# A change to a kernel

A Trainium2 kernel in raw Bass. Each change is traced through the code before it is run; then its result is given, and at the end why.

## The inputs

From the reference program:

~~~python
D_MODEL = 1024
BATCH = 1
SEQ = 256
DEPTH = 2
N_MIXERS = 2
Q_BLOCK = 128
ROPE_THETA = 10000.0
NORM_EPS = 1e-6
DIFF_HEAD_DIM = 64
DIFF_HEADS = D_MODEL // (2 * DIFF_HEAD_DIM)
DIFF_QK_WIDTH = DIFF_HEADS * 2 * DIFF_HEAD_DIM
DIFF_V_DIM = 2 * DIFF_HEAD_DIM
DIFF_V_WIDTH = DIFF_HEADS * DIFF_V_DIM
MLA_NOPE = 128
MLA_ROPE = 64
MLA_QK_DIM = MLA_NOPE + MLA_ROPE
MLA_V = 128
MLA_HEADS = D_MODEL // MLA_V
MLA_Q_LORA = 3 * D_MODEL // 8
MLA_KV_LORA = D_MODEL // 4
MLA_A_WIDTH = MLA_Q_LORA + MLA_KV_LORA + MLA_ROPE
N_GROUPS = 8
EXPERTS_PER_GROUP = 8
N_EXPERTS = N_GROUPS * EXPERTS_PER_GROUP
TOP_K = 2
EXPERT_FF = D_MODEL // 4
DEPTH_2 = 1
HEAD_DIM = 64
N_HEADS_SWA = D_MODEL // (2 * HEAD_DIM)
N_KV_SWA = max(1, N_HEADS_SWA // 4)
N_HEADS_FOX = D_MODEL // (2 * HEAD_DIM)
WINDOW = 128
BLOCK = 128
D_FF = ((8 * D_MODEL // 3 + 127) // 128) * 128
CONV_WIDTH = 3
EPS = 1e-6
NEG = -1e30
Q_A = N_HEADS_SWA * HEAD_DIM
KV_A = N_KV_SWA * HEAD_DIM
F_B = N_HEADS_FOX
def setup_inputs(seed=0):
    out = dict(first_inputs(seed))
    for name, value in second_inputs(seed + 1).items():
        if name != "x":
            out[name + "_2"] = value
    return out
def setup_inputs(seed=0):
    import zlib
    import numpy as np
    out = dict(_drawn_inputs(seed))
    spreads = {}
    factors = {'diff_lambda_k2': 4.106,
     'mla_q_a_norm': 5.603,
     'mla_kv_a_norm': 2.992,
     'mla_q_norm': 7.694,
     'mla_k_norm': 5.313,
     'moe_b_group': 3.882,
     'moe_b_expert': 3.93,
     'b_ada_2': 3.371,
     'g_attn_2': 7.717,
     'b_f_2': 3.42,
     'sinks_2': 170.309,
     'g_mlp_2': 4.803,
     'conv_b_2': 8.0}
    for name, (base, spread) in spreads.items():
        noise = np.random.default_rng([zlib.crc32(name.encode()), seed]).standard_normal(out[name].shape)
        drawn = base * np.exp(spread * noise) if base else spread * noise
        out[name] = __import__('jax').numpy.asarray(drawn.astype(out[name].dtype))
    for name, factor in factors.items():
        out[name] = (out[name] * factor).astype(out[name].dtype)
    return out
~~~

## The kernel

This version passes the check below. Parts that the changes do not touch are left out, as marked.

~~~python
import math
from contextlib import ExitStack
import numpy as np
import concourse.bass as bass
from concourse import mybir
ALU = mybir.AluOpType
ACT = mybir.ActivationFunctionType
F32 = mybir.dt.float32
I32 = mybir.dt.int32
AX = mybir.AxisListType.X
P = 128
S = 256
TT = S // P
D = 1024
DC = D // P
EPS = 1e-6
NEG = -1e30
FAR = -NEG
NB = 512
RING = 12
UNIT = 2048
# ... lines 22 to 25 left out
PER = 4
# ... lines 27 to 37 left out
HEADS = 8
ROT = 64
MLA_Q, MLA_KV, MLA_QK, NOPE = 384, 256, 192, 128
DFF = 2816
LAMBDA_INIT = 0.8 - 0.6 * math.exp(0.0)
WINDOW = 128
# ... lines 44 to 46 left out
    def __init__(self, experts, cap):
        self.experts, self.cap, self.step = experts, cap, experts * (cap + 1)
PAIR, QUAD = Kind(2, CAP), Kind(4, NARROW)
# ... lines 50 to 53 left out
    rows = [j // k.cap * (k.cap + 1) + j % k.cap for k in (PAIR, QUAD)]
# ... lines 55 to 74 left out
    diagonal, earlier = np.where(k <= q, q - k, FAR), np.where(q + P - k < WINDOW, q + P - k, FAR)
    dist = np.concatenate([diagonal, earlier, diagonal], 1)
    before = (np.arange(P)[:, None] < np.arange(P)[None, :]).astype(np.float32)
# ... lines 78 to 82 left out
def build(nc, t, out):
    with ExitStack() as ctx:
        def sb(name, shape, dt=F32):
            return ctx.enter_context(nc.sbuf_tensor(name, shape, dt))
        class Signal:
            def __init__(self, handle, base=0):
                self.sem, self.base = handle, base
# ... lines 90 to 94 left out
        def shared(kind, total):
            if kind not in counted_up:
                counted_up[kind] = [ctx.enter_context(nc.semaphore(kind)), 0]
            signal = Signal(*counted_up[kind])
            counted_up[kind][1] += total
            return signal
        X = sb("X", [P, TT, D])
# ... lines 102 to 104 left out
        A = sb("A", [P, 8192])
# ... lines 106 to 114 left out
        ident, ones, before = at["ident"], at["ones"], at["before"]
# ... lines 116 to 121 left out
        gains2 = sb("gains2", [P, 2, DC])
# ... lines 123 to 128 left out
        cond_c = small[:, 44:52]
# ... lines 130 to 138 left out
        modc = sb("modc", [P, 4, DC])
        eb = pT[:, 0:2 * FF].rearrange("p (b n) -> p b n", b=2)
        modrow = sb("modrow", [P, NB])
# ... lines 142 to 144 left out
        bank = [ctx.enter_context(nc.psum_tensor(f"bank{i}", [P, NB], F32)) for i in range(8)]
        mod_dram = nc.dram_tensor("mod_scratch", (6 * D,), F32, kind="Internal").ap()
        loaded = sem("loaded")
        unit_full = [sem(f"unit_full{i}") for i in range(RING + EXTRA)]
        unit_done = sem("unit_done")
        dve_step, pool_step = sem("dve_step"), sem("pool_step")
        class Steps:
            def __init__(self, signal):
                self.count_sem, self.n, self.eng = signal, 0, None
            def done(self, ins):
                self.n += 1
                ins.then_inc(self.count_sem.sem, 1)
                self.eng.wait_ge(*self.count_sem(self.n))
# ... lines 158 to 171 stand in the diff
            first = [RING + 2, RING + 3, RING, RING + 1] + from_ring[0:11] + [RING + 4, RING + 5, RING + 6, from_ring[11]]
# ... lines 173 to 177 left out
        def slot(u):
            s = units[u][2]
            if s < RING:
                return ring[:, s, :]
            s -= RING
            return BC[:, s * UNIT:(s + 1) * UNIT] if s < IN_BC else A[:, (s - IN_BC) * UNIT:(s - IN_BC + 1) * UNIT]
# ... lines 184 to 190 stand in the diff
        class Stage:
            tensor = vector = scalar = gpsimd = sync = staticmethod(lambda eng: None)
        def norm_stage(tile_ready, gain, shift=None, extra=(), late_root=False):
# ... lines 194 to 293 left out
        def keep_warm(pe, b, width, times=1):
            for _ in range(times):
                nc.tensor.matmul(bank[b][:, 0:width], ident, konst[:, P:P + width], start=True, stop=True)
        class OutStage:
            def __init__(self, blocks, add_to, heads_norm=None, gain=None):
                self.blocks, self.add_to, self.heads_norm, self.gain = blocks, add_to, heads_norm, gain
                self.summed, self.added = shared("block_summed", 2), shared("block_added", 2 * TT)
                self.turned = shared("turn_done", 4)
                self.out_v, self.out_a = shared("turn_out_v", TT), shared("turn_out_a", TT)
# ... lines 303 to 337 left out
            def product(self, pe, n):
                for u, view, cn, _ in self.blocks[n][1]:
# ... lines 340 to 345 left out
                    i.then_inc(unit_done.sem, 1)
            def add(self, dve, tt, n):
# ... lines 348 to 354 stand in the diff
            def tensor(self, pe, i, heads_ready):
                if self.heads_norm:
                    if i == HEADS - 1:
                        self.turn_heads(pe, 0, 0, heads_ready)
                    if i == HEADS + 2:
                        self.turn_heads(pe, 0, 1, heads_ready)
                    counts = (2, 2, 0, 2, 2, 2, 1, 1)
                else:
                    if i == HEADS:
                        self.turn_heads(pe, 0, 0, heads_ready)
                        self.turn_heads(pe, 0, 1, heads_ready)
                    counts = (0, 2, 2, 2, 2, 2, 2, 2)
                if i >= HEADS:
                    self.pieces(pe, sum(counts[:i - HEADS]), sum(counts[:i - HEADS + 1]))
                if i == 2 * HEADS - 1:
                    self.turn_heads(pe, 1, 0, heads_ready)
                    self.left = sum(counts)
# ... lines 372 to 374 left out
            def scalar(self, act, i):
                if i == (HEADS - 1 if self.heads_norm else HEADS):
                    self.evac_heads(act, 0, 0)
                if i == 2 * HEADS - 1:
                    self.evac_heads(act, 1, 0)
            def vector(self, dve, i):
                if self.heads_norm:
                    if i in (HEADS - 2, 2 * HEADS - 2):
                        self.heads_norm(dve, i // HEADS, 0)
                    if i == HEADS + 1:
                        self.heads_norm(dve, 0, 1)
                if i == (HEADS + 2 if self.heads_norm else HEADS):
                    self.evac_heads(dve, 0, 1)
                if i == 2 * HEADS - 1:
                    self.add(dve, 0, 0)
# ... lines 390 to 393 left out
        def project_stage(name, ready, lhs, blocks, evac, fold=None, sbanks=(0, 1, 2, 3), turn_next=None, parted=None,
# ... lines 395 to 399 left out
            def last_unit(n):
                return blocks[n][1][-1][0]
            def tensor(pe):
                for n, (w, parts) in enumerate(blocks):
                    if n >= 2:
                        pe.wait_ge(*copied(2 * (n - 1)))
                    total = sum(p[2] for p in parts)
                    for tiles in ([(0,), (1,)] if n == 0 else [(0, 1)]):
                        if n == 0 and not column:
                            ready(pe, tiles[0])
                        seen = 0
                        for u, view, cn, keep in parts:
                            split = parted if parted and n == 0 and tiles[0] == 0 and seen == 0 else None
                            if split:
                                pe.wait_ge(*split(16))
                            else:
                                unit_here(pe, u)
                            for tt in tiles:
                                for c in range(cn):
                                    if split and c == cn // 2:
                                        unit_here(pe, u)
                                    if n == 0 and column:
                                        column(pe, tt, seen + c)
                                    if turn_next and n == 0 and tt == 0 and seen + c == total - 2:
                                        turn_next(pe)
                                    i = nc.tensor.matmul(ps(n, tt)[:, 0:w], lhs(seen + c, tt), view(slot(u))[:, c, :],
                                                         start=(seen + c == 0), stop=(seen + c == total - 1))
                            seen += cn
                            if tiles[-1] == 1:
                                i.then_inc((unit_done if not keep else kept[0]).sem, 1)
            kept = [sem(name + "_kept")] if any(p[3] for b in blocks for p in b[1]) else [None]
# ... lines 431 to 436 left out
            def block_ready(eng, n):
# ... lines 438 to 444 stand in the diff
                    for tt in range(TT):
                        evac(eng, n, tt, ps(n, tt)[:, 0:w]).then_inc(copied.sem, 1)
                    if fold:
                        fold(eng, n)
            st.tensor, st.drain, st.copied = tensor, drain, copied
            return st
        def square_units(w, ncols, order="(p c)", kc=DC, per=4, col0=0, nb=NB):
            src = w.rearrange("(p c) n -> p c n", c=kc) if order == "(p c)" else w.rearrange("(c p) n -> p c n", p=P)
            blocks = []
            for n0 in range(0, ncols, nb):
                wd = min(nb, ncols - n0)
                parts = []
                for c0 in range(0, kc, per):
                    cn = min(per, kc - c0)
                    def view(a, wd=wd, cn=cn):
                        return a[:, 0:cn * wd].rearrange("p (c n) -> p c n", c=cn)
                    u = plan(view, src[:, c0:c0 + cn, col0 + n0:col0 + n0 + wd])
# ... lines 462 to 468 stand in the diff
            turned, out_v, out_a = (shared("turn_done", len(fills)), shared("turn_out_v", by_scalar.count(False)),
# ... lines 470 to 472 left out
# ... lines 473 to 478 stand in the diff
                        fill_ready(pe, f)
                    for k, (src, w, dst, scale) in enumerate(fill):
                        for tt in range(TT):
                            i = nc.tensor.transpose(bank[bank0 + f % 2][0:w, k * S + tt * P:k * S + (tt + 1) * P],
                                                    src(tt), ident)
                    i.then_inc(turned.sem, 1)
# ... lines 485 to 500 left out
            def vector(dve):
                evac(dve, False)
            def scalar(act):
                evac(act, True)
            def done(eng):
                eng.wait_ge(*out_v(by_scalar.count(False)))
                eng.wait_ge(*out_a(by_scalar.count(True)))
# ... lines 508 to 510 left out
        def attention_stage(name, ready, heads, scale, bias, out, filler=None, mix=False, sink=0, squares=None,
# ... lines 512 to 530 left out
            def tensor(pe):
# ... lines 532 to 554 left out
                def sum_v(i):
                    tt, h, w = place(i)
                    pe.wait_ge(*copied(i + 1))
                    if i >= 1:
                        pe.wait_ge(*stored(i))
# ... lines 560 to 566 left out
# ... lines 567 to 582 stand in the diff
# ... lines 583 to 585 left out
            def heads_out(eng, tt, g):
                if heads_ready:
                    heads_ready(eng, tt, g)
                else:
                    eng.wait_ge(*stored(HEADS * tt + 4 * g + 4))
# ... lines 591 to 648 left out
            def scalar(act):
# ... lines 650 to 661 left out
                def copy(i):
# ... lines 663 to 666 left out
                    nc.scalar.activation(turned_p[:, i % 3, 0:outs * w], turn_bank[:, 0:outs * w],
                                         ACT.Copy).then_inc(copied.sem, 1)
                exps(0)
                exps(1)
                for i in range(items):
# ... lines 672 to 679 stand in the diff
                        act.wait_ge(*stored(i))
                        squares(act, i - 1)
                    out.scalar(act, i)
                if squares:
                    act.wait_ge(*stored(items))
                    squares(act, items - 1)
            def done(eng):
                eng.wait_ge(*stored(items))
# ... lines 688 to 729 left out
        first = sem("first")
# ... lines 731 to 802 left out
        def rope_vector(dve):
            for n in range(4):
                for tt in range(TT):
# ... lines 806 to 811 left out
                    t1 = rot1[:, 0, :].rearrange("p (g d) -> p g d", d=ROT)
                    t2 = rot1[:, 1, :].rearrange("p (g d) -> p g d", d=ROT)
                    rotate(dve, x, None, ROT, 8, n // 2, tt, t1, t2)
# ... lines 815 to 821 stand in the diff
# ... lines 822 to 825 left out
        jobs = []
# ... lines 827 to 829 left out
        def t1_ready(pe):
# ... lines 831 to 874 stand in the diff
# ... lines 875 to 878 left out
        def a1_ready(pe):
            t1.ready(pe)
            pe.wait_ge(*set_up(1))
            pe.wait_ge(*p1.copied(12))
# ... lines 883 to 907 left out
        o1 = OutStage(square_units(t["diff_w_out"][0], D, order="(c p)"), add_x, sub_norm, subln)
# ... lines 909 to 915 stand in the diff
# ... lines 916 to 935 left out
# ... lines 936 to 941 stand in the diff
# ... lines 942 to 985 left out
            def first_of(dst, values, top):
# ... lines 987 to 989 left out
# ... lines 990 to 998 stand in the diff
                block(2, 24, PAIR, PAIR)
                block(3, 30, PAIR, QUAD)
# ... lines 1001 to 1006 stand in the diff
# ... lines 1007 to 1011 left out
# ... lines 1012 to 1024 stand in the diff
# ... lines 1025 to 1027 left out
                for tt in range(TT):
# ... lines 1029 to 1035 stand in the diff
                        for tt in range(TT):
# ... lines 1037 to 1073 left out
                def block(b, m, kind, following, i=None):
# ... lines 1075 to 1081 left out
                    for part in range(2):
                        for q in range(n):
                            here(u0 + part * n + q)
                        next(g).then_inc(unit_done.sem, n)
                    if i is not None or b > 0:
                        share_out(b - 1)
                        last = add_rows(i is None and b == 1)
# ... lines 1089 to 1095 stand in the diff
                                         stop=True).then_inc(replicated.sem, 1)
# ... lines 1097 to 1107 left out
                    next(g).then_inc(unit_done.sem, n)
# ... lines 1109 to 1113 left out
                for k in range(2):
# ... lines 1115 to 1121 stand in the diff
                        block(i * PER + (4 + j), 36 + 12 * j, QUAD, QUAD, i)
# ... lines 1123 to 1358 left out
            def scalar(act):
# ... lines 1360 to 1373 left out
                def copy_hidden(rows):
                    return nc.scalar.activation(hidT[:, :, 0:rows],
                                                HID[:, 0:2 * P].rearrange("p (c n) -> p c n", c=2)[:, :, 0:rows], ACT.Copy)
# ... lines 1377 to 1384 stand in the diff
                        tokens(b + 1)
                    act.wait_ge(*after_down(m, kind))
                    nc.scalar.activation(yrow[:, NB:D], SIDE[1][:, :], ACT.Copy).then_inc(rows_a.sem, 1)
# ... lines 1388 to 1400 left out
            def sync(sp):
# ... lines 1402 to 1409 stand in the diff
                    n = kind.experts
# ... lines 1411 to 1417 left out
                def load_fixed(m):
                    expert, part = m // 12 * PER + m % PER, m % 12 // PER
                    load(m, (gate_w, up_w, down_w)[part], expert)
# ... lines 1421 to 1432 stand in the diff
                sp.wait_ge(*ordered(1))
# ... lines 1434 to 1445 left out
                pool.dma_start(tables, later["experts"]).then_inc(table_in.sem, 16)
# ... lines 1447 to 1460 left out
                eng.wait_ge(*added(2 * (tt + 1)))
# ... lines 1462 to 1468 stand in the diff
        def a1_left(eng):
            a1.ready(eng)
# ... lines 1471 to 1477 stand in the diff
# ... lines 1478 to 1504 left out
        q_l = A[:, 0:3072].rearrange("p (t h d) -> p t h d", t=TT, h=HEADS)
# ... lines 1506 to 1511 left out
        def copy_kv(eng, n, tt, ps):
# ... lines 1513 to 1516 left out
            return nc.scalar.activation(v_l[:, tt, 2 * n:2 * n + 2, :], kv[:, :, NOPE:], ACT.Copy, scale=r)
# ... lines 1518 to 1523 stand in the diff
# ... lines 1524 to 1527 left out
        def q_left(pe, tt):
            pe.wait_ge(*pq.copied(8))
# ... lines 1530 to 1545 left out
        pkv = project_stage("pkv", q_left, lambda c, tt: cT[:, 3 + c, tt * P:(tt + 1) * P], kv_blocks, copy_kv,
                            lambda act, n: heads_scalar(act, (8 + 2 * n, 9 + 2 * n)))
# ... lines 1548 to 1554 left out
        def heads_vector(dve):
# ... lines 1556 to 1561 stand in the diff
# ... lines 1562 to 1580 left out
        def l_turn(name, x, k, **how):
            jobs = []
            for h in range(HEADS):
# ... lines 1584 to 1590 stand in the diff
            pool.wait_ge(*n2.rooted(TT))
            nc.gpsimd.memset(BC[ROT:P, 16 * S:32 * S], 0.0).then_inc(pe_zeroed.sem, 1)
        def l_turned(pe):
# ... lines 1594 to 1633 stand in the diff
# ... lines 1634 to 1636 left out
        def z_unit(col):
            return plan(wide_unit, in_src[:, :, col:col + 2 * P])
        z_blocks = square_units(t["w_in_2"], 264, col0=VB + 2 * P)
        z_blocks.append((2 * P, [(z_unit(VB), wide_unit, DC, False)]))
        kv_unit = z_unit(KA)
# ... lines 1642 to 1645 left out
        pz = project_stage("pz", n3.tile, hT_lhs, z_blocks, copy_z, turn_next=lambda pe: n3.turn(pe, 1),
# ... lines 1647 to 1653 stand in the diff
# ... lines 1654 to 1674 left out
        class ForgetKeys:
            def tensor(self, pe, i):
                if i < 4:
# ... lines 1678 to 1688 stand in the diff
                    channels_evac(dve, 6)
            def keys_ready(self, pe, h):
                if h == SWA_PAIRS:
                    z_left(pe, 5)
                if h == SWA_PAIRS + 2:
# ... lines 1694 to 1700 stand in the diff
# ... lines 1701 to 1724 left out
        def forget_vector(dve):
            dve.wait_ge(*pz.copied(2))
            dv.done(nc.vector.tensor_tensor(f_raw, z[:, :, FB:FB + HEADS],
                                            f_bias.unsqueeze(1).broadcast_to([P, TT, HEADS]), ALU.add))
# ... lines 1729 to 1743 stand in the diff
# ... lines 1744 to 1820 left out
            pool.dma_start(gate_bias[k], t["b_ada_2"][m * D:(m + 1) * D].partition_broadcast(P)).then_inc(gate_in[k].sem, 16)
# ... lines 1822 to 1831 left out
# ... lines 1832 to 1838 stand in the diff
        down_src = t["w_down_2"].rearrange("(c p) n -> p c n", p=P)
        up_units = [[plan(lambda a: a.rearrange("p (c n) -> p c n", c=DC), up_src[:, :, c0 + j * 256:c0 + (j + 1) * 256])
# ... lines 1841 to 1908 left out
        def mlp_scalar(act):
# ... lines 1910 to 1916 stand in the diff
# ... lines 1917 to 1990 left out
        def _(pool):
# ... lines 1992 to 2003 left out
# ... lines 2004 to 2009 stand in the diff
        @block.scalar
        def _(act):
# ... lines 2012 to 2024 left out
# ... lines 2025 to 2030 stand in the diff
# ... lines 2031 to 2033 left out
            forget_scalar(act)
            for f in (1, 3):
                channels_evac(act, f)
            a3.scalar(act)
            close_scalar(act, n4)
            mlp_scalar(act)
            last_scalar(act)
        @block.vector
        def _(dve):
            dv.eng = dve
            nc.vector.memset(pT[:, 0:NB], 0.0).then_inc(cleared.sem, 1)
# ... lines 2045 to 2050 left out
            close_vector_late(dve, o1, m1.norm)
# ... lines 2052 to 2057 stand in the diff
            a2.vector(dve)
            close_vector_late(dve, o2, m2.norm)
            m2.vector(dve)
            close_vector_ahead(dve, m2, n3)
# ... lines 2062 to 2067 stand in the diff
        def _(pe):
# ... lines 2069 to 2089 left out
            m2.tensor(pe)
# ... lines 2091 to 2096 stand in the diff
INPUTS = ["x", "attn_norm", "ffn_norm", "diff_w_in", "diff_q_norm", "diff_k_norm", "diff_lambda_q1",
# ... lines 2098 to 2118 left out
~~~

## The check

Each version is built for the chip and then run in the instruction-level simulator with its race detector on. The run must end, and the outputs must be finite and agree with the reference within bounds. A version can fail by a data race, a semaphore race, a deadlock, NaN or inf, wrong values, a read of memory that it has not written, or a refusal by the build. The simulator fills memory that was never written with NaN and refuses most reads of bytes that still belong to an earlier tile.

## Change 1, to the kernel above

~~~diff
--- before.py
+++ after.py
@@ -158,14 +158,18 @@
         dv, po = Steps(dve_step), Steps(pool_step)
         units = []
         cursor, filled, held = [0], [0] * (RING + EXTRA), [None] * (RING + EXTRA)
-        def take(s, view=None, src=None):
+        multiplied = []
+        def take(s, view=None, src=None, spread=None):
             filled[s] += 1
             units.append((view, src, s, filled[s], held[s]))
-            held[s] = len(units) - 1
-            return held[s]
-        def plan(view, src):
+            multiplied.append((multiplied[-1] if multiplied else 0) + (spread is None))
+            held[s] = unit_done(multiplied[-1]) if spread is None else spread
+            return len(units) - 1
+        def plan(view, src, spread=None):
             cursor[0] += 1
-            return take((cursor[0] - 1) % RING, view, src)
+            return take((cursor[0] - 1) % RING, view, src, spread)
+        def done_with(u):
+            return unit_done(multiplied[u])
         def plan_experts():
             base = len(units)
             from_ring = [(cursor[0] + k) % RING for k in range(RING)]
@@ -184,7 +188,7 @@
         def load_unit(sp, u):
             view, src, s, nth, earlier = units[u]
             if earlier is not None:
-                sp.wait_ge(*unit_done(earlier + 1))
+                sp.wait_ge(*earlier)
             sp.dma_start(view(slot(u)), src).then_inc(unit_full[s].sem, 16)
         def unit_here(pe, u):
             pe.wait_ge(*unit_full[units[u][2]](16 * units[u][3]))
@@ -348,7 +352,7 @@
                 if tt == 0:
                     dve.wait_ge(*self.summed(n + 1))
                 else:
-                    dve.wait_ge(*unit_done(self.blocks[n][1][-1][0] + 1))
+                    dve.wait_ge(*done_with(self.blocks[n][1][-1][0]))
                 self.add_to(tt, n, bank[2 * (1 - tt) + n][:, :]).then_inc(self.added.sem, 1)
             def ready(self, eng, tt):
                 eng.wait_ge(*self.added(2 * (tt + 1)))
@@ -438,7 +442,7 @@
                 if n in kept_of:
                     eng.wait_ge(*kept[0](kept_of[n]))
                 else:
-                    eng.wait_ge(*unit_done(last_unit(n) + 1))
+                    eng.wait_ge(*done_with(last_unit(n)))
             def drain(eng):
                 for n, (w, parts) in enumerate(blocks):
                     block_ready(eng, n)
@@ -462,7 +466,7 @@
                     parts.append((u, view, cn, False))
                 blocks.append((wd, parts))
             return blocks
-        def turn_stage(name, ready, jobs, scalar_only=False, fill_ready=None, bank0=4):
+        def turn_stage(name, ready, jobs, scalar_only=False, fill_ready=None, bank0=4, between=None):
             st = Stage()
             fills = [jobs[i:i + 2] for i in range(0, len(jobs), 2)]
             by_scalar = [scalar_only or f % 2 == 1 for f in range(len(fills))]
@@ -473,6 +477,8 @@
             def tensor(pe):
                 ready(pe)
                 for f, fill in enumerate(fills):
+                    if between:
+                        between(pe, f)
                     if f >= 2:
                         left(pe, f - 2)
                     if fill_ready:
@@ -567,16 +573,14 @@
                 for i in range(ahead):
                     score(i)
                 if filler:
-                    filler.tensor(pe, 0)
+                    filler.tensor(pe, DC - 1, DC)
                 if beside:
                     beside.tensor(pe, 0)
                 for i in range(items):
                     turn(i)
                     if i + ahead < items:
                         score(i + ahead)
-                    if filler and i + 1 < HEADS:
-                        filler.tensor(pe, i + 1)
-                    if filler and i == HEADS + 2:
+                    if filler and i == HEADS + 1:
                         filler.bank_read(pe)
                     if beside:
                         beside.tensor(pe, i + 1)
@@ -672,8 +676,8 @@
                     copy(i)
                     if i + 2 < items:
                         exps(i + 2)
-                    if filler and i < HEADS:
-                        filler.scalar(act, i)
+                    if filler and i == 0:
+                        filler.scalar(act)
                     if beside:
                         beside.scalar(act, i)
                     if squares and i >= 1:
@@ -815,7 +819,10 @@
                     dve.wait_ge(*p1_rs(j + 1))
                     r = stat[:, 80 + 8 * (j % 2):88 + 8 * (j % 2)].unsqueeze(2).broadcast_to([P, 8, ROT])
                     dv.done(nc.vector.tensor_tensor(x, t1, r, ALU.mult))
+                    if j == 5:
+                        cond1.vector(dve, 2)
             nc.vector.tensor_copy(stat[:, 8:9], stat[:, 64:65]).then_inc(p1_qk.sem, 1)
+            cond1.vector(dve, DC - 2)
         def rope_gpsimd(pool):
             for j in range(8):
                 pool.wait_ge(*p1_ss(j + 1))
@@ -831,44 +838,54 @@
             pe.wait_ge(*p1_qk(1))
         t1 = turn_stage("t1", t1_ready, jobs)
         class Conditioning:
-            def __init__(self, g0, g1, heads, at_bank):
-                self.bank = bank[at_bank]
+            def __init__(self, g, at_bank, spread=DC):
+                self.g, self.bank, self.units, self.spread = g, bank[at_bank], [], spread
+                self.copied, self.stored = shared("mod_copied", 1), shared("mod_stored", 16)
+                self.formed, self.n = shared("mod_formed", spread), 0
+            def plan(self, n):
                 w = t["w_ada_2"].rearrange("(p c) n -> p c n", c=DC)
-                total = g1 - g0
-                self.jobs = [[] for _ in range(heads)]
-                self.copied = shared("mod_copied", total)
-                self.stored = shared("mod_stored", 16 * total)
-                self.total, self.g0 = total, g0
-                for k in range(total * DC):
-                    g, c = g0 + k // DC, k % DC
-                    u = plan(lambda a: a, w[:, c, g * UNIT:(g + 1) * UNIT])
-                    self.jobs[k * heads // (total * DC)].append((g, c, u))
-            def tensor(self, pe, h):
-                for g, c, u in self.jobs[h]:
-                    if c == 0 and g > self.g0:
-                        pe.wait_ge(*self.copied(g - self.g0))
-                    unit_here(pe, u)
+                for c in range(len(self.units), len(self.units) + n):
+                    self.units.append(plan(lambda a: a, w[:, c, self.g * UNIT:(self.g + 1) * UNIT],
+                                           self.formed(c + 2) if c < self.spread - 1 else None))
+            def vector(self, dve, n):
+                for c in range(self.n, self.n + n):
+                    u = self.units[c]
+                    unit_here(dve, u)
+                    if c == 0:
+                        i = nc.vector.tensor_scalar(slot(u), slot(u), cond_c[:, 0:1], None, ALU.mult)
+                    else:
+                        dve.wait_ge(*self.formed(c))
+                        i = nc.vector.scalar_tensor_tensor(out=slot(u), in0=slot(u), scalar=cond_c[:, c:c + 1],
+                                                           in1=slot(self.units[c - 1]), op0=ALU.mult, op1=ALU.add)
+                    i.then_inc(self.formed.sem, 1)
+                self.n += n
+            def tensor(self, pe, first, last):
+                for c in range(first, last):
+                    u = self.units[c]
+                    if c == self.spread - 1:
+                        pe.wait_ge(*self.formed(self.spread))
+                        rows = ones[:, 0:32]
+                    else:
+                        unit_here(pe, u)
+                        rows = cond_c[:, c:c + 1].broadcast_to([P, 32])
                     for q in range(4):
-                        i = nc.tensor.matmul(self.bank[32 * q:32 * q + 32, :], cond_c[:, c:c + 1].broadcast_to([P, 32]),
-                                             slot(u)[:, q * NB:(q + 1) * NB], start=(c == 0), stop=(c == DC - 1))
+                        i = nc.tensor.matmul(self.bank[32 * q:32 * q + 32, :], rows, slot(u)[:, q * NB:(q + 1) * NB],
+                                             start=(c == self.spread - 1), stop=(c == DC - 1))
                     i.then_inc(unit_done.sem, 1)
-            def scalar(self, act, h):
-                for g, c, u in self.jobs[h]:
-                    if c < DC - 1:
-                        continue
-                    j = g - self.g0
-                    act.wait_ge(*unit_done(u + 1))
-                    if g > 0:
-                        act.wait_ge(*self.stored(16 * j))
-                    nc.scalar.activation(modrow[:, :], self.bank[:, :], ACT.Copy).then_inc(self.copied.sem, 1)
-                    act.wait_ge(*self.copied(j + 1))
-                    act.dma_start(mod_dram[g * UNIT:(g + 1) * UNIT].rearrange("(q n) -> q n", q=4),
-                                  modrow[0:P:32, :]).then_inc(self.stored.sem, 16)
+            def scalar(self, act):
+                act.wait_ge(*done_with(self.units[-1]))
+                if self.g > 0:
+                    act.wait_ge(*self.stored(0))
+                nc.scalar.activation(modrow[:, :], self.bank[:, :], ACT.Copy).then_inc(self.copied.sem, 1)
+                act.wait_ge(*self.copied(1))
+                act.dma_start(mod_dram[self.g * UNIT:(self.g + 1) * UNIT].rearrange("(q n) -> q n", q=4),
+                              modrow[0:P:32, :]).then_inc(self.stored.sem, 16)
             def bank_read(self, eng):
-                eng.wait_ge(*self.copied(self.total))
+                eng.wait_ge(*self.copied(1))
             def ready(self, eng):
-                eng.wait_ge(*self.stored(16 * self.total))
-        cond1 = Conditioning(0, 1, HEADS, 3)
+                eng.wait_ge(*self.stored(16))
+        cond1, cond2, cond3 = Conditioning(0, 3), Conditioning(1, 3, 6), Conditioning(2, 3)
+        cond1.plan(DC)
         def diff_head(h):
             def part(m):
                 a, b = m * ROT, (m + 1) * ROT
@@ -909,7 +926,7 @@
         a1 = attention_stage("a1", a1_ready, [diff_head(h) for h in range(HEADS)], ROT ** -0.5, causal_bias, o1,
                              filler=cond1, mix=True, squares=sub_squares,
                              heads_ready=lambda eng, tt, g: eng.wait_ge(*n_out(2 * tt + g + 1)))
-        def moe(layer, name, x_ready, x_free, rows_free, slots_free, filler, after_norm=None,
+        def moe(layer, name, x_ready, x_free, rows_free, slots_free, early, after_norm=None,
                 last_vector=None):
             st = Stage()
             nrm = norm_stage(x_ready, gains[:, 1, layer, :], late_root=True)
@@ -936,6 +953,7 @@
             f_v, f_diagonal, f_replicated = sem(name + "_f_v"), sem(name + "_f_diagonal"), sem(name + "_f_replicated")
             gate_w, up_w, down_w = (t["moe_w_gate"][layer], t["moe_w_up"][layer], t["moe_w_down"][layer])
             base = plan_experts()
+            base_done = multiplied[base] - 1
             hot = A[:, 4096:4352].rearrange("p (t n) -> p t n", t=TT)
             share = A[:, 4352:4608]
             share_2 = A[:, 4608:4864]
@@ -990,9 +1008,9 @@
                 dv.done(nc.vector.scalar_tensor_tensor(out=dst, in0=seen, scalar=1.0, in1=equal,
                                                        op0=ALU.is_equal, op1=ALU.mult))
             def after_gates(m, kind):
-                return unit_done(m + (base + 2 * kind.experts))
+                return unit_done(m + (base_done + 2 * kind.experts))
             def after_down(m, kind):
-                return unit_done(m + (base + 3 * kind.experts))
+                return unit_done(m + (base_done + 3 * kind.experts))
             def first_blocks(block):
                 block(0, 0, QUAD, QUAD)
                 block(1, 12, QUAD, PAIR)
@@ -1001,6 +1019,8 @@
             def first_col(b):
                 return (0, QUAD.step, PAIR_COL, PAIR_COL + PAIR.step)[b] if b < 4 else QUAD_COL + (b - 4) * QUAD.step
             def tensor(pe):
+                def stand_in(times):
+                    keep_warm(pe, 1, NB, times)
                 pe.wait_ge(*table_in(48))
                 def logit(tt, c):
                     return nc.tensor.matmul(LOGITS[:, tt * 72:(tt + 1) * 72], hT_lhs(c, tt), router_w[:, c, :],
@@ -1012,13 +1032,11 @@
                 for c in range(DC // 2, DC):
                     nrm.column(pe, 0, c)
                     logit(0, c)
-                filler.tensor(pe, 0)
                 for c in range(DC):
                     nrm.column(pe, 1, c)
                     i = logit(1, c)
                 i.then_inc(logits.sem, 1)
-                for k in range(1, 6):
-                    filler.tensor(pe, k)
+                stand_in(4)
                 pe.wait_ge(*picked(1))
                 nc.tensor.matmul(COUNTS[:, 0:E], before, both[:, 0, :], start=True, stop=True)
                 nc.tensor.matmul(COUNTS[:, E:2 * E], ones, both[:, 0, :], start=True, stop=False)
@@ -1029,7 +1047,6 @@
                     i = nc.tensor.matmul(TOTALS[0:E, E:E + 8], both[:, tt, :], ones[:, 0:8], start=(tt == 0),
                                          stop=(tt == TT - 1))
                 i.then_inc(counted.sem, 1)
-                filler.tensor(pe, 6)
                 def gather(b):
                     pe.wait_ge(*one_hot(b + 1))
                     for c in range(DC):
@@ -1089,7 +1106,6 @@
                         if following is None:
                             last.then_inc(last_share.sem, 1)
                     if i is None and b == 0:
-                        filler.bank_read(pe)
                         pe.wait_ge(*diagonal(1))
                         nc.tensor.matmul(bank[0][:, :], ones, col_diag.rearrange("p k t s -> p (k t s)"), start=True, stop=True)
                         nc.tensor.matmul(bank[1][:, :], ones, weight_diag.rearrange("p k t s -> p (k t s)"), start=True,
@@ -1115,7 +1131,6 @@
                     i = nc.tensor.matmul(RANKS[:, (k + 1) * E:(k + 2) * E], ranks[:, 140 + k:141 + k].broadcast_to([E, P]),
                                          ident[0:E, 0:E], start=True, stop=True)
                 i.then_inc(rank_spread.sem, 1)
-                filler.tensor(pe, 7)
                 first_blocks(block)
                 with pe.Fori(0, LOOPED) as i:
                     for j in range(PER):
@@ -1377,8 +1392,6 @@
                 def block(b, m, kind, following, i=None):
                     act.wait_ge(*after_gates(m, kind))
                     nc.scalar.activation(eb[:, 0, :], GATE[:, 0:FF], ACT.Exp, scale=-1.0).then_inc(exped.sem, 1)
-                    if i is None and b == 0:
-                        filler.scalar(act, 7)
                     act.wait_ge(*h_turned(b + 1))
                     copy_hidden(P).then_inc(hT_ready.sem, 1)
                     if following is not None:
@@ -1402,8 +1415,10 @@
                 def load(m, w, expert, i=None):
                     u = base + m
                     s, earlier = units[u][2], units[u][4]
-                    if earlier is not None:
-                        sp.wait_ge(*unit_done(earlier + 1 if i is None else i * (12 * PER) + (earlier + 1)))
+                    if earlier is not None and i is None:
+                        sp.wait_ge(*earlier)
+                    elif earlier is not None:
+                        sp.wait_ge(earlier[0], i * (12 * PER) + earlier[1])
                     expert_src = w[bass.ds(expert, 1), :, :].rearrange("e (p c) n -> p (e c n)", p=P)
                     sp.dma_start(slot(u), expert_src).then_inc(unit_full[s].sem, 16)
                 def load_block(m, kind, numbers, parts=(0, 1, 2), i=None):
@@ -1421,12 +1436,19 @@
                 rows_free(sp)
                 load_fixed(16)
                 load_fixed(17)
-                for m, free in slots_free:
+                ring_first = list(range(4, 4 + early))
+                at_once = [slots_free[0:2], slots_free[2:]]
+                for m, free in at_once[0]:
+                    free(sp)
+                    load_fixed(m)
+                for m in ring_first:
+                    load_fixed(m)
+                for m, free in at_once[1]:
                     free(sp)
                     load_fixed(m)
                 x_free(sp)
                 load_fixed(15)
-                for m in range(4, 15):
+                for m in range(4 + early, 15):
                     load_fixed(m)
                 for m in range(18, 24):
                     load_fixed(m)
@@ -1462,7 +1484,6 @@
             st.tensor, st.vector, st.scalar, st.gpsimd, st.sync = tensor, vector, scalar, gpsimd, sync
             st.product, st.add, st.ready = product, add, tile_done
             return st
-        cond2 = Conditioning(1, 2, 8, 1)
         m1_base = len(units)
         def scored_by(stage, maps, item):
             return lambda eng: eng.wait_ge(*stage.scored(maps * (item + 1)))
@@ -1471,7 +1492,7 @@
             eng.wait_ge(*n_sq(TT * HEADS))
         first_half, second_half = scored_by(a1, 2, HEADS + 3), scored_by(a1, 2, 2 * HEADS - 1)
         m1 = moe(0, "m1", o1.ready, a1_left, t1.ready,
-                 [(0, t1.ready), (1, t1.ready), (2, first_half), (3, second_half)], cond2)
+                 [(0, t1.ready), (1, t1.ready), (2, first_half), (3, second_half)], 8)
         m1_units = (m1_base, m1_base + 3 * E)
         n2 = norm_stage(m1.ready, gains[:, 0, 1, :], late_root=True)
         A_WIDTH = MLA_Q + MLA_KV + ROT
@@ -1518,6 +1539,7 @@
         pq = project_stage("pq", lambda pe, tt: t3.ready(pe), lambda c, tt: cT[:, c, tt * P:(tt + 1) * P],
                            square_units(t["mla_w_qb"][0], 1536, kc=3, per=3, nb=2 * MLA_QK), copy_q,
                            lambda act, n: heads_scalar(act, (2 * n, 2 * n + 1)))
+        cond2.plan(4)
         kv_src = t["mla_w_kvb"][0].rearrange("(p c) n -> p c n", c=2)
         kv_blocks = []
         for n in range(2):
@@ -1556,6 +1578,7 @@
             for tt in range(TT):
                 nc.vector.tensor_copy(k_l[:, tt, :, NOPE:], hn[:, tt, MLA_Q + MLA_KV:A_WIDTH].unsqueeze(1)
                                       .broadcast_to([P, HEADS, ROT])).then_inc(l_pe.sem, 1)
+            cond2.vector(dve, 2)
             dve.wait_ge(*l_pe(2))
             n = L_HEADS
             t1_, t2_ = (a[:, 1536:1536 + n * ROT].rearrange("p (h d) -> p h d", h=n) for a in l_spare)
@@ -1584,7 +1607,14 @@
                 jobs.append((lambda tt, h=h: x[:, tt, h, 0:NOPE], P, nopeT[:, h, k, :], mla_gain[:, 5 + k:6 + k]))
                 jobs.append((lambda tt, h=h: x[:, tt, h, NOPE:], ROT, peT[0:ROT, h, k, :], None))
             return turn_stage(name, lambda pe: pe.wait_ge(*l_qk(8 * k + 8)), jobs, **how)
-        t4q = l_turn("t4q", q_l, 0, scalar_only=True)
+        def in_turns(pe, f):
+            if f == 0:
+                pe.wait_ge(*pkv.copied(8))
+            if f == 2:
+                cond2.tensor(pe, 5, 7)
+            if f == 3:
+                cond2.tensor(pe, 7, 8)
+        t4q = l_turn("t4q", q_l, 0, scalar_only=True, between=in_turns)
         t4k = l_turn("t4k", k_l, 1, bank0=6)
         def rotary_zero_gpsimd(pool):
             m1.ready(pool, 1)
@@ -1594,40 +1624,54 @@
             pe.wait_ge(*pe_zeroed(1))
             t4q.ready(pe)
             t4k.ready(pe)
+        def latents_ready(pe):
+            l_turned(pe)
+            cond2.bank_read(pe)
         def latent_head(h):
             pairs = [(lambda tt, x=x: x[:, h, 0, tt * P:(tt + 1) * P], lambda k0, k1, x=x: x[:, h, 1, k0:k1])
                      for x in (nopeT, peT)]
             return [pairs], lambda kt, m: v_l[:, kt, h, :]
+        cond2.plan(4)
         o2 = OutStage(square_units(t["mla_w_out"][0], D, order="(c p)"), add_x)
-        a2 = attention_stage("a2", l_turned, [latent_head(h) for h in range(HEADS)], MLA_QK ** -0.5, causal_bias, o2)
-        cond3 = Conditioning(2, 3, 8, 1)
+        a2 = attention_stage("a2", latents_ready, [latent_head(h) for h in range(HEADS)], MLA_QK ** -0.5, causal_bias, o2)
         m2_base = len(units)
         def rows_turned(eng):
             t4q.ready(eng)
             t4k.ready(eng)
         first_half_2, second_half_2 = scored_by(a2, 1, HEADS + 3), scored_by(a2, 1, 2 * HEADS - 1)
         m2 = moe(1, "m2", o2.ready, a2.ready, rows_turned,
-                 [(0, first_half_2), (2, first_half_2), (1, second_half_2), (3, second_half_2)], cond3, lambda pool: conditioning_gpsimd(pool),
+                 [(0, first_half_2), (2, first_half_2), (1, second_half_2), (3, second_half_2)], 8, lambda pool: conditioning_gpsimd(pool),
                  lambda dve: conditioning_vector(dve))
         m2_units = (m2_base, m2_base + 3 * E)
         mod_in, mod_ready = sem("mod_in"), sem("mod_ready")
         b_cols = stat[:, 256:288].rearrange("p (k c) -> p k c", k=4)
         MOD = (0, 1, 3, 4)
+        def load_columns(pool, k):
+            m = MOD[k]
+            pool.dma_start(modc[:, k, :], mod_dram[m * D:(m + 1) * D].rearrange("(p c) -> p c", c=DC)
+                           ).then_inc(mod_in.sem, 16)
+            pool.dma_start(b_cols[:, k, :], t["b_ada_2"][m * D:(m + 1) * D].rearrange("(p c) -> p c", c=DC)
+                           ).then_inc(mod_in.sem, 16)
         def conditioning_gpsimd(pool):
+            cond1.ready(pool)
+            cond2.ready(pool)
+            for k in range(3):
+                load_columns(pool, k)
+        def scale_column(k):
+            dv.done(nc.vector.tensor_scalar(modc[:, 2 * k + 1, :], modc[:, 2 * k + 1, :], 1.0, None, ALU.add))
+            return nc.vector.tensor_tensor(modc[:, 2 * k + 1, :], modc[:, 2 * k + 1, :], gains2[:, k, :], ALU.mult)
+        def conditioning_vector(dve):
+            dve.wait_ge(*mod_in(16 * 6))
+            dv.done(nc.vector.tensor_tensor(modc[:, 0:3, :], modc[:, 0:3, :], b_cols[:, 0:3, :], ALU.add))
+            scale_column(0).then_inc(mod_ready.sem, 1)
+            dve.wait_ge(*mod_ready(1))
+        def last_column_gpsimd(pool):
             cond3.ready(pool)
-            for k, m in enumerate(MOD):
-                pool.dma_start(modc[:, k, :], mod_dram[m * D:(m + 1) * D].rearrange("(p c) -> p c", c=DC)
-                               ).then_inc(mod_in.sem, 16)
-                pool.dma_start(b_cols[:, k, :], t["b_ada_2"][m * D:(m + 1) * D].rearrange("(p c) -> p c", c=DC)
-                               ).then_inc(mod_in.sem, 16)
-        def conditioning_vector(dve):
+            load_columns(pool, 3)
+        def last_column_vector(dve):
             dve.wait_ge(*mod_in(16 * 8))
-            dv.done(nc.vector.tensor_tensor(modc[:, :, :], modc[:, :, :], b_cols, ALU.add))
-            for k in range(2):
-                dv.done(nc.vector.tensor_scalar(modc[:, 2 * k + 1, :], modc[:, 2 * k + 1, :], 1.0, None, ALU.add))
-                i = nc.vector.tensor_tensor(modc[:, 2 * k + 1, :], modc[:, 2 * k + 1, :], gains2[:, k, :], ALU.mult)
-            i.then_inc(mod_ready.sem, 1)
-            dve.wait_ge(*mod_ready(1))
+            dv.done(nc.vector.tensor_tensor(modc[:, 3, :], modc[:, 3, :], b_cols[:, 3, :], ALU.add))
+            scale_column(1).then_inc(mod_ready.sem, 1)
         n3 = norm_stage(m2.ready, modc[:, 1, :], shift=modc[:, 0, :], extra=[(mod_ready, 1)])
         z = A[:, 0:TT * HYB_IN].rearrange("p (t n) -> p t n", t=TT)
         QA, KA, VA, QB, KB, VB, FB = 0, 512, 640, 768, 1280, 1792, 2304
@@ -1647,7 +1691,10 @@
                            column=n3.column)
         kT = BC[:, 0:6 * S].rearrange("p (j s) -> p j s", s=S)
         qT = BC[:, 6 * S:14 * S].rearrange("p (j s) -> p j s", s=S)
-        turned_units = [kv_unit] + [z_unit(col) for col in (QA, QA + 2 * P, QB, QB + 2 * P, KB, KB + 2 * P)]
+        turned_units = [kv_unit]
+        for col, n in zip((QA, QA + 2 * P, QB, QB + 2 * P, KB, KB + 2 * P), (3, 1, 2, 1, 1, 0)):
+            cond3.plan(n)
+            turned_units.append(z_unit(col))
         z_out_v, z_out_a = sem("z_out_v"), sem("z_out_a")
         def z_left(eng, f):
             eng.wait_ge(*(z_out_a if f % 2 else z_out_v)(f // 2 + 1))
@@ -1678,11 +1725,14 @@
                     f = 5 + i // 2
                     if i % 2 == 0:
                         z_left(pe, f - 4 if f == 5 else 4)
+                    if i == 0:
+                        cond3.bank_read(pe)
                     channel_block(pe, f, i % 2)
                 elif i < HEADS:
                     keep_warm(pe, 3, 2 * P)
             def scalar(self, act, i):
                 if i == 0:
+                    cond3.scalar(act)
                     channels_evac(act, 5)
             def vector(self, dve, i):
                 if i == 2:
@@ -1694,7 +1744,7 @@
                     z_left(pe, 6)
         forget_keys = ForgetKeys()
         def channels_evac(eng, f):
-            eng.wait_ge(*unit_done(turned_units[f] + 1))
+            eng.wait_ge(*done_with(turned_units[f]))
             ps = channel_bank(f)
             copy = (lambda dst, src: nc.scalar.activation(dst, src, ACT.Copy)) if f % 2 else nc.vector.tensor_copy
             pairs = ps[:, :].rearrange("p (j s) -> p j s", j=2)
@@ -1729,15 +1779,18 @@
             nc.vector.tensor_scalar(f_low, f_raw, 0.0, None, ALU.min)
             dv.done(nc.vector.tensor_scalar(f_abs, f_raw, -1.0, None, ALU.mult))
             nc.vector.tensor_tensor(f_abs, f_abs, f_raw, ALU.max).then_inc(fx.sem, 1)
+            cond3.vector(dve, 3)
             dve.wait_ge(*fx_exp(1))
             nc.vector.tensor_scalar(f_abs, f_abs, 1.0, None, ALU.add).then_inc(fx.sem, 1)
             dve.wait_ge(*fx_log(1))
             nc.vector.tensor_tensor(f_log, f_low, f_abs, ALU.subtract).then_inc(fx_ready.sem, 1)
             channels_evac(dve, 0)
+            cond3.vector(dve, 4)
             channels_evac(dve, 2)
             dve.wait_ge(*fx_sum(1))
             nc.vector.tensor_scalar(f_sum, bank[7][:, 0:TT * HEADS].rearrange("p (t h) -> p t h", t=TT), ROT ** 0.5, None,
                                     ALU.mult).then_inc(fx_col.sem, 1)
+            cond3.vector(dve, 1)
             dve.wait_ge(*fx_turned(1))
             nc.vector.tensor_copy(fT, bank[7][0:HEADS, 0:S]).then_inc(fx_rows.sem, 1)
             channels_evac(dve, 4)
@@ -1832,7 +1885,7 @@
         o3 = OutStage(square_units(t["w_out_2"], D, order="(c p)"), gated(0))
         a3 = attention_stage("a3", z_ready, [head_pair(h) for h in range(HEADS)], ROT ** -0.5, bias3, o3, sink=SWA_PAIRS,
                              turned_in=pT3, beside=forget_keys)
-        n4 = norm_stage(o3.ready, modc[:, 3, :], shift=modc[:, 2, :])
+        n4 = norm_stage(o3.ready, modc[:, 3, :], shift=modc[:, 2, :], extra=[(mod_ready, 2)])
         FB_ = DFF // P
         PAIRS = FB_ // 2
         up_src = t["w_up_2"].rearrange("(p c) n -> p c n", c=DC)
@@ -1910,7 +1963,7 @@
             for j in range(PAIRS):
                 for h in range(2):
                     n = 2 * j + h
-                    act.wait_ge(*unit_done(up_units[j][h] + 1))
+                    act.wait_ge(*done_with(up_units[j][h]))
                     if j >= 2:
                         act.wait_ge(*raw_used(n - 3))
                     nc.scalar.activation(raw[:, j % 2, h, :], bank[n % 4][:, :], ACT.Copy).then_inc(raw_copied.sem, 1)
@@ -2004,6 +2057,7 @@
             tables_gpsimd(pool)
             gate1_gpsimd(pool)
             bias_gpsimd(pool)
+            last_column_gpsimd(pool)
             n4.root(pool)
             gate2_gpsimd(pool)
             last_gpsimd(pool)
@@ -2025,6 +2079,7 @@
             pq.drain(act)
             pkv.drain(act)
             t4q.scalar(act)
+            cond2.scalar(act)
             t4k.scalar(act)
             a2.scalar(act)
             close_scalar(act, m2.norm)
@@ -2052,6 +2107,7 @@
             m1.vector(dve)
             close_vector_late(dve, m1, n2, first_added=False)
             fold_rope(1)
+            cond2.vector(dve, 4)
             t3.vector(dve)
             heads_vector(dve)
             t4k.vector(dve)
@@ -2062,6 +2118,7 @@
             forget_vector(dve)
             gate_vector(dve, 0)
             a3.vector(dve)
+            last_column_vector(dve)
             close_vector(dve, o3, n4)
             mlp_vector(dve)
         @block.tensor
@@ -2091,6 +2148,7 @@
             close_tensor_short(pe, m2, n3)
             pz.tensor(pe)
             channels_tensor(pe)
+            cond3.tensor(pe, DC - 1, DC)
             a3.tensor(pe)
             close_tensor(pe, o3, n4)
             mlp_tensor(pe)
~~~

### Trace

**Step 1. The hunks in order.**
- `take`/`plan`: `held[s]` becomes a wait pair. `multiplied` counts the units that raise `unit_done`. `done_with(u)` is new.
- `load_unit`, `OutStage.add`, `block_ready`, `channels_evac`, `mlp_scalar`: they wait on the new pairs.
- `turn_stage`: a `between(pe, f)` hook.
- Attention: PE calls the filler once before the loop, `bank_read` moves to `HEADS + 1`, and ACT calls it at `i == 0`.
- `rope_vector`: `cond1.vector(2)` at `j == 5`, then 6 more after `p1_qk`.
- `Conditioning`: DVE folds weight chunks in the ring slots, counted by `mod_formed`; PE sums the last into bank 3. The instances are cond1 (spread 8), cond2 (6) and cond3 (8).
- `moe`: filler removed, `base_done`, `keep_warm` on bank 1, a new load order with `early`.
- cond2's first units are planned after `pq`, and it goes into `heads_vector` and `t4q`; `latents_ready` is new.
- `modc` columns 0 to 2 are loaded in m2, and column 3 around a3. `mod_ready` reaches 2.
- cond3: units among the z units, DVE work in `forget_vector`, PE work before a3, and the `bank_read` and `scalar` calls in `ForgetKeys`.

**Step 2. Do the unit counts still agree with PE order?** For a normal unit, `multiplied[u]` counts it and all earlier normal units. `base_done = multiplied[base] - 1` is the count before the experts. A spread unit c holds its slot until `formed(c + 2)`, which is DVE chunk c+1, the last reader of slot c. For cond1, c=0 waits for 2, c=6 waits for 8, and c=7 is a normal unit. PE raises `unit_done` for cond1 c=7 before o1, as planned. For cond2, c=5,6,7 come after the `pkv` units and before o2; PE runs them inside `t4q`, which matches. For cond3 the plan counts are 3,1,2,1,1,0, so c=7 lies between `turned_units[4]` and `turned_units[5]`. PE runs it after `channels_tensor` and before the f=5 and f=6 blocks. The body of `channels_tensor` is left out, but it fits.

**Step 3. Are the shared signals consistent?** `mod_formed` has bases 0, 8 and 14. `mod_stored` has bases 0, 16 and 32, so cond2's `stored(0)` is cond1's 16, which guards `modrow`. `mod_copied` has bases 0, 1 and 2. Each chunk waits for `formed(c)` before reading the previous slot, the same-engine wait the Trainium skill asks for on VectorE. `scalar_tensor_tensor` takes two SBUF inputs from partition 0 and a [P,1] scalar, so the operands are legal. In `load`, the loop uses `earlier[0]` and `earlier[1]`; looped units follow expert units, whose pair is `unit_done`.

**Step 4. Does cond1 run through?** DVE finishes all eight chunks in `rope_vector`. On PE, `filler.tensor(pe, DC - 1, DC)` waits for `formed(8)`, which needs no output of a1. ACT reads bank 3 at `i == 0`, after `copy(0)`. PE's `bank_read` is at i = 9, long after `turn(0)`, so no cycle forms. The writer of `cond_c` before the new DVE read is in left-out lines; that stays open.

**Step 5. cond2.** `in_turns` at f=0 waits for `pkv.copied(8)`, all evacuations of blocks 0 to 3, before bank 3 is written at f=2. The matmuls there wait for `formed(6)`, given by four chunks before `t3.vector` and two in `heads_vector`. ACT runs `t4q.scalar`, then `cond2.scalar`, which waits for c=7 at f=3. `latents_ready` on PE waits for `copied(1)` before a2, and ACT reaches `cond2.scalar` before `t4k.scalar` and `a2.scalar`. PE must first complete `t4k.ready`, whose ACT share follows `cond2.scalar`, so the order holds.

**Step 6. moe.** `stand_in(4)` writes bank 1 after both tiles' logits, so tile 1's adds from banks 0 and 1 are already done. The later start matmul into bank 1 is on PE too. The width of `konst` is left out. The slots of m = 4 to 11 wait on their own held pairs.

**Step 7. modc.** `conditioning_vector` waits for 96, given by six DMAs. The last two are issued after `cond3.ready`, which comes after DVE has passed that point, so the 96 is unambiguous. Columns 0, 1 and 3 of `MOD` lie in g = 0, 0 and 1; the fourth lies in g = 2. The values fit.

**Step 8. Does cond3's bank read fit inside a3?** PE, in `a3.tensor`, runs:

`for i in range(ahead): score(i)`, then `beside.tensor(pe, 0)`, and only then `for i in range(items): turn(i)`.

`beside` is `forget_keys`. Its tensor at i=0 does `z_left(pe, 1)` and then the new `cond3.bank_read(pe)`, that is `eng.wait_ge(*self.copied(1))`, `mod_copied` at 3. The value is 2 after cond1 and cond2. The only third increment is in `Conditioning.scalar` of cond3, on ACT.

ACT calls it only from `ForgetKeys.scalar` with `if i == 0`, reached from `beside.scalar(act, i)`. In `a3.scalar` the order is `exps(0)`, `exps(1)`, then for i=0: `copy(0)`, `exps(2)`, and only after that `beside.scalar(act, 0)`.

Can `copy(0)` finish before `turn(0)`? It copies `turn_bank` into `turned_p`, which is the result of PE's `turn(0)`. Its wait lines are left out. A copy of what PE turns must wait for that turn, and the kernel before the change had to be free of races there. `exps(2)` behind it also needs `score(2)`, which PE issues only in the loop after `turn(0)` unless `ahead` exceeds 2.

So PE stands at `mod_copied >= 3` before `turn(0)`. ACT stands at `copy(0)` waiting for `turn(0)`, with the increment of `mod_copied` behind it on the same queue. The Trainium skill states that ScalarE's queue is strict FIFO, so ACT cannot skip ahead.

**Step 9. Is there an escape?** A lower threshold would release PE, but the base of cond3's `copied` is 2, since three signals of total 1 are taken in the order cond1, cond2, cond3. No other line in the diff increments `mod_copied`. Before the change, PE waited at this place only for `z_left(pe, 1)`, given by `channels_evac(act, 1)` ahead of `a3.scalar`, so there was no cycle. The cycle does not depend on timing.

**Step 10. Another place.** `cond3.tensor` writes bank 3 before PE's printed `z_left(pe, 1)`. Whether an earlier channel block used bank 3 depends on `channel_bank`, which is left out, so a race there cannot be asserted.

**Step 11. Weighing.** The cycle in a3 between PE's `cond3.bank_read` and ACT's `copy(0)` is met on every schedule. The open points (`cond_c` readiness, `channel_bank`) are only possible, though they would show earlier. The forecast is that the run stops in a3 with PE and ACT waiting on each other.

Verdict before the run: it deadlocks (chance of passing: 5 in 100).

### Result

The version failed with a data race.

~~~text
PsumBankConflict: PSUM bank conflict (core 0): PE WRITE(bank3) and the earlier Activation READ(bank3) both use PSUM bank 3, partitions 0-31, and nothing orders them: the earlier instruction is Activation instruction #516 and engine PE is only synchronized with Activation instructions through #515.
Prior Instruction I-2983 : ACT Activation wait:S[unit_done]>=423 out=[dt.float32@BC_set+1536:[[10240, 128], [1, 512]]] in=[dt.float32@bank3_set:[[512, 128], [1, 512]], 0, 1, 0] func=ActivationFunctionType.Copy  update:S[z_out_a]++1
Current Instruction I-9216 :  PE Matmult wait:S[mod_formed]>=22 out=[dt.float32@bank3_set:[[512, 32], [1, 512]]] in=[dt.float32@ring_set+14336:[[24576, 128], [1, 512]], dt.float32@konst_set+256:[[1024, 128], [1, 32]]] start_tensor_calc=True stop_tensor_calc=True tile_size=(128, 32) tile_position=(0, 0) 
~~~

## Trying a fix

The current instruction is `cond3.tensor`'s matmul into bank 3: it waits for `mod_formed` 22, base 14 plus 8. The earlier ACT read copies bank 3 to `BC` column 1536, the start of `qT`, and raises `z_out_a` to 1: very likely `channels_evac(act, 1)`. In the printed lines PE waits for `z_out_a` 1 only in `z_left(pe, 1)`, inside `beside.tensor(pe, 0)`, after the matmul. The added `cond3.tensor` before `a3.tensor` set this off, so the wait must precede that call. Step 8's cycle would show next: PE waits for `mod_copied` 3 before `turn(0)`, ACT raises it after `copy(0)`. PE's wait must stay ahead of channel block 5, which likely reuses bank 3, so ACT's `cond3.scalar` has to move before `a3.scalar`, where it needs only what PE issues before a3.

~~~diff
--- before.py
+++ after.py
@@ -1733,5 +1733,4 @@
             def scalar(self, act, i):
                 if i == 0:
-                    cond3.scalar(act)
                     channels_evac(act, 5)
             def vector(self, dve, i):
@@ -2090,4 +2089,5 @@
             for f in (1, 3):
                 channels_evac(act, f)
+            cond3.scalar(act)
             a3.scalar(act)
             close_scalar(act, n4)
@@ -2149,4 +2149,5 @@
             pz.tensor(pe)
             channels_tensor(pe)
+            z_left(pe, 1)
             cond3.tensor(pe, DC - 1, DC)
             a3.tensor(pe)
~~~

The wait for `z_out_a` 1 orders bank 3's reader before the four matmuls. ACT then copies the bank before a3 begins, so PE's wait for `mod_copied` 3 is met without `turn(0)`. Semaphore totals do not change. ACT now stands before a3 until DVE has formed all eight chunks, which needs nothing printed from `a3.scalar`. The left-out lines of `channels_tensor` and `forget_scalar`, and the untested last column of `modc`, are the remaining risks. Chance of passing: 84 in 100.

The patched version passed the check.

The run confirms the wait for `z_out_a` and the earlier `cond3.scalar` together; neither was run alone, and the patched version was not run on a chip. It cures the race. ACT now finishes cond3's copy before a3's first exponentials. That PE waits for `z_out_a` 1 "only" in `ForgetKeys.tensor` holds for printed lines; the bodies of `channels_tensor`, `channel_bank` and `forget_scalar` were guessed at.

## Why change 1 failed

The message gives the rule, and the Trainium skill's PSUM page agrees: a PE write and a ScalarE read of one bank and quadrant at once raise `PSUM_COLLISION`, and the reader mostly gets wrong data. A write landing before the read would also replace block 1's values. Results on a chip can be wrong when the timing allows either.

Before the change, the next printed write that very likely goes to block 1's bank was block 5, and `z_left(pe, 1)` stood ahead of it. DVE's `mod_formed` count cannot replace that wait: the printed waits of `forget_vector` do not include ACT's evacuation.

The trace in hindsight. Step 10 went wrong. It named this very write and `z_left(pe, 1)`, then dropped the point: "a race there cannot be asserted". Printed lines point to it. In `ForgetKeys.tensor`, `z_left(pe, f - 4 ...)` for f = 5 makes block 5 wait until block 1's bank is read out. The added `cond3.bank_read(pe)`, directly before `channel_block(pe, f, i % 2)`, suggests that this bank is the conditioning bank, 3. So block 1 very likely lay in bank 3, and its evacuation had to be waited for before `cond3.tensor`. The message and the passing run bear this out: the read of bank 3 writes the start of `qT` and raises `z_out_a`, and a wait for the first such increment was enough.

Step 11 then ranked the later cycle first, although it said itself that the open points would show earlier.

The cycle of steps 8 and 9 holds in the printed order, if `copy(0)` waits for `turn(0)` in its left-out lines, but no run reached it, since the race stopped the run first. The patched version does not have it: `cond3.scalar(act)` moved ahead of `a3.scalar(act)`.

To carry over. When a change puts a PSUM write ahead of an existing wait that guards the same bank, find the bank's last reader on each engine and check that a wait which orders it, directly or through another engine, also precedes the new write; waits placed beside the old write can show which block shares the bank.
